# Attention scores on half-array matmuls, with K stored as one hi/lo split tile instead of two zero-padded tiles

A Trainium2 kernel in Tile, reviewed for correctness before it was run.

## The reference

~~~python
import math
import jax, jax.numpy as jnp
from jax import lax
import numpy as np
D_MODEL = 2048
BATCH = 1
SEQ = 256
DEPTH = 1
HGRN_WIDTH = D_MODEL // 2
HGRN_HEAD_DIM = 128
HGRN_HEADS = HGRN_WIDTH // HGRN_HEAD_DIM
HGRN_CHUNK = 64
ATTN_HEAD_DIM = 64
ATTN_HEADS = (D_MODEL // 2) // ATTN_HEAD_DIM
ATTN_KV_HEADS = 4
ATTN_WIDTH = ATTN_HEADS * ATTN_HEAD_DIM
KV_WIDTH = ATTN_KV_HEADS * ATTN_HEAD_DIM
WINDOW = 128
CONV_WIDTH = D_MODEL // 2
CONV_K = 3
N_BUCKETS = 32
MAX_DISTANCE = 128
ALPHA = (2.0 * DEPTH) ** 0.25
BETA = (8.0 * DEPTH) ** -0.25
LN_EPS = 1e-5
RMS_EPS = 1e-6
SPLIT_SIZES = (
    HGRN_WIDTH, HGRN_WIDTH, HGRN_WIDTH, HGRN_WIDTH,
    ATTN_WIDTH, KV_WIDTH, KV_WIDTH, ATTN_WIDTH,
    CONV_WIDTH, CONV_WIDTH, CONV_WIDTH, CONV_WIDTH,
    D_MODEL, D_MODEL, D_MODEL,
)
N_IN = sum(SPLIT_SIZES)
kernel_name = "hybrid_hgrn2_swa_sink_shortconv_gated_merge"
def layer_norm(x, g, b):
    xf = x.astype(jnp.float32)
    mu = jnp.mean(xf, axis=-1, keepdims=True)
    var = jnp.mean(jnp.square(xf - mu), axis=-1, keepdims=True)
    return ((xf - mu) * lax.rsqrt(var + LN_EPS) * g.astype(jnp.float32) + b.astype(jnp.float32)).astype(x.dtype)
def t5_bucket(dist):
    max_exact = N_BUCKETS // 2
    is_small = dist < max_exact
    logd = jnp.log(jnp.maximum(dist, 1).astype(jnp.float32) / max_exact) / math.log(MAX_DISTANCE / max_exact)
    large = max_exact + (logd * (N_BUCKETS - max_exact)).astype(jnp.int32)
    large = jnp.minimum(large, N_BUCKETS - 1)
    return jnp.where(is_small, dist, large)
def band_relative_bias(rel_bias):
    i = jnp.arange(WINDOW)[:, None]
    j = jnp.arange(2 * WINDOW)[None, :]
    rel = jnp.clip(WINDOW + i - j, 0, WINDOW - 1)
    bucket = t5_bucket(rel)
    return jnp.transpose(rel_bias[bucket], (2, 0, 1)).astype(jnp.float32)
def hgrn2_mixer(q, f_logit, inp, lb):
    bsz, t, _ = q.shape
    h, d, c = HGRN_HEADS, HGRN_HEAD_DIM, HGRN_CHUNK
    nc = t // c
    qf = jax.nn.silu(q.astype(jnp.float32)) * (d ** -0.5)
    f = lb + (1.0 - lb) * jax.nn.sigmoid(f_logit.astype(jnp.float32))
    k = 1.0 - f
    g = jnp.log(f)
    v = inp.astype(jnp.float32)
    def to_chunks(a):
        return jnp.transpose(a.reshape(bsz, nc, c, h, d), (1, 0, 3, 2, 4))
    causal = jnp.tril(jnp.ones((c, c), dtype=bool))
    def step(state, chunk):
        qc, kc, vc, gc = chunk
        b = jnp.cumsum(gc, axis=2)
        inter = jnp.einsum('bhtk,bhkv->bhtv', qc * jnp.exp(b), state)
        diff = b[:, :, :, None, :] - b[:, :, None, :, :]
        decay = jnp.exp(jnp.where(causal[None, None, :, :, None], diff, -jnp.inf))
        scores = jnp.einsum('bhtk,bhsk,bhtsk->bhts', qc, kc, decay)
        intra = jnp.einsum('bhts,bhsv->bhtv', scores, vc)
        b_end = b[:, :, -1, :]
        k_to_end = kc * jnp.exp(b_end[:, :, None, :] - b)
        new_state = jnp.exp(b_end)[..., None] * state + jnp.einsum('bhsk,bhsv->bhkv', k_to_end, vc)
        return new_state, inter + intra
    s0 = jnp.zeros((bsz, h, d, d), jnp.float32)
    _, o = lax.scan(step, s0, (to_chunks(qf), to_chunks(k), to_chunks(v), to_chunks(g)))
    return jnp.transpose(o, (1, 0, 3, 2, 4)).reshape(bsz, t, h, d)
def swa_sink_attention(q, k, v, bias, sinks):
    bsz, t, _ = q.shape
    w, dh, kvh = WINDOW, ATTN_HEAD_DIM, ATTN_KV_HEADS
    grp = ATTN_HEADS // kvh
    nb = t // w
    qb = q.reshape(bsz, nb, w, kvh, grp, dh)
    kb = k.reshape(bsz, nb, w, kvh, dh)
    vb = v.reshape(bsz, nb, w, kvh, dh)
    def with_prev(a):
        prev = jnp.concatenate([jnp.zeros_like(a[:, :1]), a[:, :-1]], axis=1)
        return jnp.concatenate([prev, a], axis=2)
    kw, vw = with_prev(kb), with_prev(vb)
    s = jnp.einsum('bnqhgd,bnkhd->bhgnqk', qb, kw).astype(jnp.float32) * (dh ** -0.5)
    s = s + bias.reshape(kvh, grp, 1, w, 2 * w)
    i = jnp.arange(w)[:, None]
    j = jnp.arange(2 * w)[None, :]
    rel = w + i - j
    band = (rel >= 0) & (rel < w)
    key_pos = jnp.arange(nb)[:, None, None] * w - w + j[None]
    mask = band[None] & (key_pos >= 0)
    s = jnp.where(mask, s, -jnp.inf)
    sink = sinks.astype(jnp.float32).reshape(kvh, grp, 1, 1, 1)
    m = jnp.maximum(jnp.max(s, axis=-1, keepdims=True), sink)
    p = jnp.exp(s - m)
    p = p / (jnp.sum(p, axis=-1, keepdims=True) + jnp.exp(sink - m))
    o = jnp.einsum('bhgnqk,bnkhd->bnqhgd', p.astype(v.dtype), vw)
    return o.reshape(bsz, t, ATTN_WIDTH)
def short_gated_conv(b_gate, c_gate, xin, conv_w):
    h = c_gate * xin
    hp = jnp.pad(h, ((0, 0), (CONV_K - 1, 0), (0, 0)))
    t = h.shape[1]
    y = conv_w[0] * hp[:, 0:t] + conv_w[1] * hp[:, 1:t + 1] + conv_w[2] * hp[:, 2:t + 2]
    return b_gate * y
def setup_inputs(seed: int = 0) -> dict:
    key = jax.random.key(seed)
    ks = jax.random.split(key, 13)
    nrm = jax.random.normal
    f32 = jnp.float32
    return {
        "x": nrm(ks[0], (BATCH, SEQ, D_MODEL), f32),
        "w_in": nrm(ks[1], (DEPTH, D_MODEL, N_IN), f32) * D_MODEL ** -0.5,
        "w_proj_hgrn": nrm(ks[2], (DEPTH, HGRN_WIDTH, D_MODEL), f32) * (HGRN_WIDTH ** -0.5 * BETA),
        "w_proj_attn": nrm(ks[3], (DEPTH, ATTN_WIDTH, D_MODEL), f32) * (ATTN_WIDTH ** -0.5 * BETA),
        "w_proj_conv": nrm(ks[4], (DEPTH, CONV_WIDTH, D_MODEL), f32) * (CONV_WIDTH ** -0.5 * BETA),
        "w_out": nrm(ks[5], (DEPTH, D_MODEL, D_MODEL), f32) * (D_MODEL ** -0.5 * BETA),
        "lb_param": nrm(ks[6], (DEPTH, HGRN_WIDTH), f32) * 0.5,
        "hgrn_norm_g": 1.0 + 0.02 * nrm(ks[7], (DEPTH, HGRN_WIDTH), f32),
        "attn_sinks": nrm(ks[8], (DEPTH, ATTN_HEADS), f32),
        "conv_w": nrm(ks[9], (DEPTH, CONV_K, CONV_WIDTH), f32) * CONV_K ** -0.5,
        "rel_bias": nrm(ks[10], (N_BUCKETS, ATTN_HEADS), f32) * 0.1,
        "ln_g": 1.0 + 0.02 * nrm(ks[11], (DEPTH, D_MODEL), f32),
        "ln_b": 0.02 * nrm(ks[12], (DEPTH, D_MODEL), f32),
    }
def reference(x, w_in, w_proj_hgrn, w_proj_attn, w_proj_conv, w_out, lb_param, hgrn_norm_g,
              attn_sinks, conv_w, rel_bias, ln_g, ln_b):
    bsz, t, _ = x.shape
    split_idx = [int(s) for s in np.cumsum(SPLIT_SIZES)[:-1]]
    lb_soft = jax.nn.softmax(lb_param.astype(jnp.float32), axis=0)
    lower_bounds = jnp.cumsum(lb_soft, axis=0) - lb_soft[0:1]
    bias = band_relative_bias(rel_bias)
    for l in range(DEPTH):
        u = x @ w_in[l]
        (a_q, a_f, a_i, a_g, b_q, b_k, b_v, b_g,
         c_b, c_c, c_x, c_g, m_a, m_b, m_c) = jnp.split(u, split_idx, axis=-1)
        o_a = hgrn2_mixer(a_q, a_f, a_i, lower_bounds[l])
        o_a = o_a * lax.rsqrt(jnp.mean(jnp.square(o_a), axis=-1, keepdims=True) + RMS_EPS)
        o_a = o_a.reshape(bsz, t, HGRN_WIDTH) * hgrn_norm_g[l].astype(jnp.float32)
        y_a = (o_a.astype(x.dtype) * jax.nn.silu(a_g)) @ w_proj_hgrn[l]
        o_b = swa_sink_attention(b_q, b_k, b_v, bias, attn_sinks[l])
        y_b = (o_b * jax.nn.silu(b_g)) @ w_proj_attn[l]
        o_c = short_gated_conv(c_b, c_c, c_x, conv_w[l])
        y_c = (o_c * jax.nn.silu(c_g)) @ w_proj_conv[l]
        merged = jax.nn.sigmoid(m_a) * y_a + jax.nn.sigmoid(m_b) * y_b + jax.nn.sigmoid(m_c) * y_c
        y = merged @ w_out[l]
        x = layer_norm(ALPHA * x + y, ln_g[l], ln_b[l])
    return x
_first_inputs = setup_inputs
def setup_inputs(seed=0):
    import zlib
    import numpy as np
    out = dict(_first_inputs(seed))
    spreads = {}
    factors = {'w_proj_attn': 2.895,
     'hgrn_norm_g': 8.0,
     'attn_sinks': 8.0,
     'rel_bias': 8.0,
     'ln_g': 2.91,
     'ln_b': 2.906}
    for name, (base, spread) in spreads.items():
        noise = np.random.default_rng([zlib.crc32(name.encode()), seed]).standard_normal(out[name].shape)
        drawn = base * np.exp(spread * noise) if base else spread * noise
        out[name] = __import__('jax').numpy.asarray(drawn.astype(out[name].dtype))
    for name, factor in factors.items():
        out[name] = (out[name] * factor).astype(out[name].dtype)
    return out
_narrow_inputs = setup_inputs
def setup_inputs(seed=0):
    out = dict(_narrow_inputs(seed))
    wider = {'hgrn_norm_g': 5.31, 'attn_sinks': 3.42, 'ln_g': 3.27, 'ln_b': 3.27}
    for name, times in wider.items():
        mean = out[name].mean()
        out[name] = (mean + times * (out[name] - mean)).astype(out[name].dtype)
    return out
_drawn_inputs = setup_inputs
def setup_inputs(seed=0):
    import zlib
    import numpy as np
    out = dict(_drawn_inputs(seed))
    spreads = {}
    factors = {}
    for name, (base, spread) in spreads.items():
        noise = np.random.default_rng([zlib.crc32(name.encode()), seed]).standard_normal(out[name].shape)
        drawn = base * np.exp(spread * noise) if base else spread * noise
        out[name] = __import__('jax').numpy.asarray(drawn.astype(out[name].dtype))
    for name, factor in factors.items():
        out[name] = (out[name] * factor).astype(out[name].dtype)
    return out
~~~

## The kernel before

This version passed the check below.

~~~python
import math
from contextlib import ExitStack
import numpy as np
import concourse.bass as bass
import concourse.tile as tile
from concourse import mybir
from concourse.masks import make_identity
F32 = mybir.dt.float32
F32R = mybir.dt.float32r
U8 = mybir.dt.uint8
AF = mybir.ActivationFunctionType
ALU = mybir.AluOpType
AX = mybir.AxisListType
P = 128
T = 256
D = 2048
KT = D // P
NC = 512
HW = 1024
HD = 128
AH = 16
DH = 64
KVH = 4
ALPHA = 2.0 ** 0.25
LN_EPS = 1e-5
RMS_EPS = 1e-6
NEG = -3.0e38
LEVELS = (4, 8, 16)
EYE, NEAR, FAR, MASKS = 0, {1: 128, 2: 192}, 320, 512
BIG = 2.0 ** 64
LN_BIG = 64.0 * math.log(2.0)
HALF = 1024
W2 = 8
WARM = 2
POOL = 512
AI, AG = 0, 2
PAIRS = (0, 1, 0, 1, 0, 1, 0, 1)
AQ, AFG, BQ, BG, BK, BV = 0, 4, 8, 12, 16, 17
CB, CC, CX, CG = 18, 22, 26, 30
def hybrid_kernel(ctx, tc, a, out):
    nc = tc.nc
    PSUM = bass.MemoryType.PSUM
    const = ctx.enter_context(tc.tile_pool(name="const", bufs=1))
    rawp = ctx.enter_context(tc.tile_pool(name="rawp", bufs=3))
    hip = ctx.enter_context(tc.tile_pool(name="hip", bufs=4))
    lop = ctx.enter_context(tc.tile_pool(name="lop", bufs=4))
    w8 = ctx.enter_context(tc.tile_pool(name="w8", bufs=12))
    sm = ctx.enter_context(tc.tile_pool(name="sm", bufs=4))
    mixers = ctx.enter_context(ExitStack())
    w4 = mixers.enter_context(tc.tile_pool(name="w4", bufs=7))
    drp = ctx.enter_context(tc.tile_pool(name="drp", bufs=1, space=bass.MemoryType.DRAM))
    accp = ctx.enter_context(tc.tile_pool(name="accp", bufs=4, space=PSUM))
    bgp = ctx.enter_context(tc.tile_pool(name="bgp", bufs=4, space=PSUM))
    def t8(shape, name, dt=F32):
        return w8.tile(shape, dt, tag="w8", name=name)
    def t4(shape, name, dt=F32):
        return w4.tile(shape, dt, tag="w4", name=name)
    def t2(shape, name, dt=F32):
        return w4.tile(shape, dt, tag="w2", name=name, bufs=W2)
    def bank(name):
        return bgp.tile([P, NC], F32, tag="bg", name=name)
    def f32(ap):
        return ap.bitcast(F32)
    xs = [t8([P, 4, 2, T], f"xs{i}", F32R) for i in range(4)]
    def split_to(dst, src):
        nc.scalar.copy(out=dst[:, :, 0], in_=src)
        nc.vector.tensor_sub(out=dst[:, :, 1], in0=src, in1=f32(dst[:, :, 0]))
    def load_x(k0, n):
        xr = t4([P, n, T], f"xr{k0}")
        nc.sync.dma_start(out=xr, in_=a["xT"][:, k0 : k0 + n])
        return xs[k0 // 4][:, k0 % 4 : k0 % 4 + n], xr
    tasks = []
    def pump(n=1):
        while n and tasks:
            try:
                next(tasks[0])
                n -= 1
            except StopIteration:
                tasks.pop(0)
    def load_granule(src):
        raw = rawp.tile([P, 2, HALF], F32, tag="raw", name="raw")
        nc.sync.dma_start(out=raw, in_=src.rearrange("p (s n) -> p s n", s=2))
        return raw
    def split_w(r, hi=None, lo=None):
        hi = hi if hi is not None else hip.tile([P, HALF], F32R, tag="hi", name="hi")
        lo = lo if lo is not None else lop.tile([P, HALF], F32R, tag="lo", name="lo")
        nc.scalar.copy(out=hi, in_=r)
        nc.vector.tensor_sub(out=lo, in0=r, in1=f32(hi))
        return hi, lo
    def first_granule(src, k0, pieces):
        raw = rawp.tile([P, 2 * HALF], F32, tag="raw", name="raw")
        loaded = []
        at = 0
        for n in pieces:
            x = load_x(k0 + at, n)
            c = slice(at * NC, (at + n) * NC)
            nc.sync.dma_start(out=raw[:, c], in_=src[:, c])
            loaded.append((x, c))
            at += n
        halves = []
        for x, c in loaded:
            split_to(*x)
            if c.start % HALF == 0:
                halves.append((hip.tile([P, HALF], F32R, tag="hi", name="hi"), lop.tile([P, HALF], F32R, tag="lo", name="lo")))
            w = slice(c.start % HALF, c.start % HALF + c.stop - c.start)
            split_w(raw[:, c], *[y[:, w] for y in halves[-1]])
        return halves
    def accumulators():
        return [accp.tile([P, NC], F32, tag="acc", name="acc") for _ in range(2)]
    def rows(acc, xk, hi, lo, ts, first, last):
        nc.tensor.matmul(out=acc, lhsT=xk[:, 0, ts], rhs=hi, start=first, stop=False)
        nc.tensor.matmul(out=acc, lhsT=xk[:, 1, ts], rhs=hi, start=False, stop=False)
        nc.tensor.matmul(out=acc, lhsT=xk[:, 0, ts], rhs=lo, start=False, stop=last)
    def columns(acc, xk, hi, lo, first, last):
        if not first:
            nc.tensor.matmul(out=acc[:, :T], lhsT=lo, rhs=xk[:, 0], start=False, stop=False)
        nc.tensor.matmul(out=acc, lhsT=hi, rhs=xk, start=first, stop=last)
        if first:
            nc.tensor.matmul(out=acc[:, :T], lhsT=lo, rhs=xk[:, 0], start=False, stop=False)
    def gemm(src, xs, n, major, first=None):
        acc = accumulators()
        per = HALF // n
        kt = src.shape[0] * 2 * per
        k = 0
        for g in range(src.shape[0]):
            if first:
                halves = first_granule(src[g], k, first[g])
            else:
                raw = load_granule(src[g])
            for s in range(2):
                hi, lo = halves[s] if first else split_w(raw[:, s])
                for j in range(per):
                    xk = xs[k // 4][:, k % 4]
                    for b in range(2):
                        c = slice(b * P, b * P + P)
                        if major == "rows":
                            w = slice(j * n, j * n + n)
                            rows(acc[b][:, :n], xk, hi[:, w], lo[:, w], c, k == 0, k == kt - 1)
                        else:
                            w = slice(j * n + b * P, j * n + b * P + P)
                            columns(acc[b], xk, hi[:, w], lo[:, w], k == 0, k == kt - 1)
                    k += 1
                pump()
        return acc
    def rows512(c, first=None):
        return gemm(a["w_rows"][c], xs, NC, "rows", first)
    def columns256(c):
        return gemm(a["w_cols"][c], xs, T, "columns")
    def total(out, acc, p=slice(0, P)):
        rest = sm.tile([P, T], F32, name="rest", bufs=3)
        nc.scalar.copy(out=rest[p], in_=acc[p, T:])
        nc.vector.tensor_add(out=out, in0=acc[p, :T], in1=rest[p])
    def swish(out, x, scale=1.0):
        nc.scalar.activation(out=out, in_=x, func=AF.Sigmoid)
        nc.vector.scalar_tensor_tensor(out=out, in0=x, scalar=scale, in1=out, op0=ALU.mult, op1=ALU.mult)
    def constants():
        c = {}
        c["ident"] = const.tile([P, P], F32, name="ident")
        make_identity(nc, c["ident"])
        one = t2([P, P], "one")
        nc.vector.memset(one, 1.0)
        c["ones"] = const.tile([P, P], F32R, name="ones")
        nc.vector.tensor_copy(out=c["ones"], in_=one)
        c["mhalf"] = const.tile([P, 8], F32, name="mhalf")
        nc.vector.memset(c["mhalf"], -0.5)
        c["lnw"] = const.tile([P, 1], F32, name="lneps")
        nc.vector.memset(c["lnw"], LN_EPS)
        c["mask"] = const.tile([P, MASKS], U8, name="mask")
        mask = t4([P, MASKS], "maskf")
        nc.sync.dma_start(out=mask, in_=a["mask"])
        nc.vector.tensor_copy(out=c["mask"], in_=mask)
        c["gn"] = const.tile([P, HW], F32, name="gn")
        nc.sync.dma_start(out=c["gn"], in_=a["hgrn_norm_g"].partition_broadcast(P))
        c["cw"] = const.tile([P, 8, 3], F32, name="cw")
        nc.sync.dma_start(out=c["cw"], in_=a["conv_w"])
        c["sink"] = const.tile([P, AH], F32, name="sink")
        nc.sync.dma_start(out=c["sink"], in_=a["attn_sinks"].partition_broadcast(P))
        c["nsink"] = const.tile([P, AH], F32, name="nsink")
        nc.vector.tensor_scalar_mul(c["nsink"], c["sink"], -1.0)
        lbp = sm.tile([P, 8], F32, name="lbp")
        nc.sync.dma_start(out=lbp, in_=a["lb_param"])
        e = sm.tile([P, 8], F32, name="lbe")
        nc.vector.tensor_sub(out=e, in0=lbp, in1=lbp)
        nc.scalar.activation(out=e, in_=e, func=AF.Exp)
        r = sm.tile([P, 8], F32, name="lbr")
        nc.vector.reciprocal(out=r, in_=e)
        nc.vector.tensor_mul(out=e, in0=e, in1=r)
        c["lb"] = const.tile([P, 8], F32, name="lb")
        nc.vector.tensor_sub(out=c["lb"], in0=e, in1=e)
        c["oml"] = const.tile([P, 8], F32, name="oml")
        nc.vector.tensor_scalar(out=c["oml"], in0=c["lb"], scalar1=-1.0, scalar2=1.0,
                                op0=ALU.mult, op1=ALU.add)
        return c
    def load_bias(c):
        rb = sm.tile([32, AH], F32, name="rb")
        nc.gpsimd.dma_start(out=rb, in_=a["rel_bias"])
        oh = t4([32, 384], "oh")
        nc.gpsimd.dma_start(out=oh, in_=a["onehot"])
        neg = t4([AH, 384], "neg")
        nc.gpsimd.dma_start(out=neg, in_=a["negmask"].partition_broadcast(AH))
        ps = bank("bias_ps")
        nc.tensor.matmul(out=ps[:AH, :384], lhsT=rb, rhs=oh, start=True, stop=True)
        nc.vector.tensor_add(out=neg, in0=ps[:AH, :384], in1=neg)
        dr = drp.tile([AH, 384], F32, name="bias_dr")
        nc.gpsimd.dma_start(out=dr, in_=neg)
        c["bias"] = dr
    def transpose_pairs(srcs, name):
        for i in range(0, len(srcs), 2):
            ps = bank(name)
            for j in range(2):
                for t in range(2):
                    o = (2 * j + t) * P
                    nc.tensor.transpose(out=ps[:, o : o + P], in_=srcs[i + j][t], identity=C["ident"])
            yield i, ps.rearrange("p (j t) -> p j t", j=2)
    def rows_out(acc, name, silu=False):
        y = t4([P, 2, NC], name)
        for t in range(2):
            if silu:
                swish(y[:, t], acc[t])
            else:
                nc.scalar.copy(out=y[:, t], in_=acc[t])
        return y
    def forget(hf, u, f, acc):
        for b in range(2):
            total(f[:, b], acc[b])
        nc.scalar.activation(out=f, in_=f, func=AF.Sigmoid)
        for b in range(2):
            h = 4 * hf + 2 * u + b
            nc.vector.tensor_scalar(out=f[:, b], in0=f[:, b], scalar1=C["oml"][:, h : h + 1],
                                    scalar2=C["lb"][:, h : h + 1], op0=ALU.mult, op1=ALU.add)
    def hgrn(hf, fk, q, v, gate):
        f, k = fk[:, 0], fk[:, 1]
        nc.vector.tensor_scalar(out=k, in0=f, scalar1=-1.0, scalar2=1.0, op0=ALU.mult, op1=ALU.add)
        yield
        ps_ = t8([P, 2, 4, T], "PS")
        pre, suf = ps_[:, 0], ps_[:, 1]
        big = t4([P, 4, T], "big")
        nc.vector.tensor_scalar(out=big, in0=f, scalar1=2.0**-32, scalar2=BIG, op0=ALU.is_lt, op1=ALU.mult)
        nc.vector.scalar_tensor_tensor(out=pre, in0=big, scalar=1.0, in1=f, op0=ALU.max, op1=ALU.mult)
        nc.scalar.activation(out=pre, in_=pre, func=AF.Ln)
        yield
        nc.vector.scalar_tensor_tensor(out=pre, in0=big, scalar=-LN_BIG / BIG, in1=pre, op0=ALU.mult, op1=ALU.add)
        nc.gpsimd.memset(suf, 0.0)
        yield
        st = t8([P, 4, 2, P], "st")
        nc.gpsimd.memset(st, 0.0)
        kp = t8([P, 2, 4, T], "kp")
        nc.gpsimd.memset(kp, 0.0)
        def near(e, dst, mask):
            hi, lo = t2([P, 512], "nh", F32R), t2([P, 512], "nl", F32R)
            nc.scalar.copy(out=hi, in_=e)
            nc.vector.tensor_sub(out=lo, in0=e, in1=f32(hi))
            yield
            ps = bank("near")
            nc.tensor.matmul(out=ps, lhsT=C["ones"], rhs=hi, start=True, stop=False)
            nc.tensor.matmul(out=ps, lhsT=C["ones"], rhs=lo, start=False, stop=True)
            r = mask.shape[-1]
            nc.vector.copy_predicated(out=dst, mask=mask, data=ps.rearrange("p (x b r) -> p x b r", x=dst.shape[1], r=r))
        for i in range(2):
            e = t2([P, 2, T], "e")
            nc.vector.tensor_mul(out=e, in0=q[:, 2 * i : 2 * i + 2], in1=k[:, 2 * i : 2 * i + 2])
            yield from near(e.rearrange("p h t -> p (h t)"), st[:, 2 * i : 2 * i + 2].rearrange("p h t (o r) -> p (h t) o r", o=1),
                 C["mask"][:, EYE : EYE + P].rearrange("p (a o r) -> p a o r", a=1, o=1).to_broadcast([P, 4, 1, P]))
            yield
        s01 = None
        for n, h in enumerate((1, 2, 4, 8, 16, 32, 64, 128)):
            nb = T // (2 * h)
            def halves(x, h=h):
                y = x.rearrange("p h t -> p (h t)").rearrange("p (b two r) -> p b two r", two=2, r=h)
                return y[:, :, 0], y[:, :, 1]
            qlo, qup = halves(q)
            klo, kup = halves(k)
            plo, pup = halves(pre)
            slo, sup = halves(suf)
            flo, fup = halves(f)
            qc = t2([P, 4, P], "qc")
            qv = qc.rearrange("p h t -> p (h t)").rearrange("p (b r) -> p b r", r=h)
            kk = kp[:, n % 2]
            if h == 1:
                nc.vector.tensor_mul(out=qv, in0=qup, in1=fup)
                kv = klo
            else:
                eu = t2([P, 512], "eu")
                el = t2([P, 512], "el")
                euv = eu.rearrange("p (b r) -> p b r", r=h)
                elv = el.rearrange("p (b r) -> p b r", r=h)
                nc.scalar.activation(out=euv, in_=pup, func=AF.Exp)
                nc.scalar.activation(out=elv, in_=slo, func=AF.Exp)
                nc.vector.tensor_mul(out=qv, in0=qup, in1=euv)
                kv = elv if h == 2 else halves(kk)[0]
                nc.vector.tensor_mul(out=kv, in0=klo, in1=elv)
            if h < 128:
                nc.vector.tensor_add(out=slo, in0=slo, in1=pup[:, :, h - 1 : h].to_broadcast([P, 4 * nb, h]))
                nc.vector.tensor_add(out=pup, in0=pup, in1=plo[:, :, h - 1 : h].to_broadcast([P, 4 * nb, h]))
            yield
            if h < 128:
                b = 64 // h
                dst = st.rearrange("p h t (b two r) -> p (h t) b two r", two=2, r=h)[:, :, :, 1]
            if h <= 2:
                for j in range(h):
                    e = t2([P, 512], "e")
                    nc.vector.tensor_mul(out=e.rearrange("p (b r) -> p b r", r=h), in0=qv,
                                         in1=kv[:, :, j : j + 1].to_broadcast([P, 4 * nb, h]))
                    yield from near(e, dst, C["mask"][:, NEAR[h] + 64 * j : NEAR[h] + 64 * j + 64]
                         .rearrange("p (a b r) -> p a b r", a=1, r=h).to_broadcast([P, 8, b, h]))
                    yield
                continue
            ps = bank("lev")
            if 32 <= h < 128:
                for hd in range(4):
                    for t in range(2):
                        for i in range(b):
                            s_ = slice(2 * h * i, 2 * h * i + h)
                            o = (2 * hd + t) * h
                            nc.tensor.matmul(out=ps[s_, o : o + h],
                                             lhsT=kk[:, hd, t * P + s_.start : t * P + s_.stop],
                                             rhs=qc[:, hd, t * 64 + i * h : t * 64 + i * h + h], start=True, stop=True)
                for i in range(b):
                    s_ = slice(2 * h * i, 2 * h * i + h)
                    nc.scalar.copy(out=dst[s_, :, i], in_=ps[s_, : 8 * h].rearrange("p (x r) -> p x r", x=8))
            elif h < 128:
                for hd in range(4):
                    for t in range(2):
                        o = (2 * hd + t) * 16
                        for i in range(4):
                            nc.tensor.matmul(out=ps[32 * i : 32 * i + 32, o : o + 16],
                                             lhsT=kk[:, hd, t * P + 32 * i : t * P + 32 * i + 32],
                                             rhs=qc[:, hd, t * 64 + 16 * i : t * 64 + 16 * i + 16],
                                             start=True, stop=True)
                for i in range(4):
                    r_ = slice(32 * i, 32 * i + 32)
                    m = (C["mask"][r_, FAR + 64 * (n - 2) + 16 * i : FAR + 64 * (n - 2) + 16 * i + 16]
                         .rearrange("p (a b r) -> p a b r", a=1, r=h).to_broadcast([32, 8, 16 // h, h]))
                    nc.vector.copy_predicated(out=dst[r_, :, 16 // h * i : 16 // h * (i + 1)], mask=m,
                                              data=ps[r_, : 8 * 16].rearrange("p (x b r) -> p x b r", x=8, r=h))
            else:
                for hd in range(4):
                    nc.tensor.matmul(out=ps[:, hd * P : hd * P + P], lhsT=kk[:, hd, 0:P], rhs=qc[:, hd],
                                     start=True, stop=True)
                s01 = t2([P, 4, P], "s01")
                nc.scalar.copy(out=s01, in_=ps.rearrange("p (h t) -> p h t", h=4))
            yield
        ss = sm.tile([P, 8], F32, name="ss")
        pvs = []
        for t in range(2):
            ps = bank("pv")
            for hd in range(4):
                c = slice(hd * P, hd * P + P)
                if t:
                    nc.tensor.matmul(out=ps[:, c], lhsT=s01[:, hd], rhs=v[:, 0, c], start=True, stop=False)
                nc.tensor.matmul(out=ps[:, c], lhsT=st[:, hd, t], rhs=v[:, t, c], start=(t == 0), stop=True)
            for hd in range(4):
                sq = sm.tile([P, P], F32, name="sq", bufs=1)
                nc.scalar.activation(out=sq, in_=ps[:, hd * P : hd * P + P], func=AF.Square,
                                     accum_out=ss[:, 4 * t + hd : 4 * t + hd + 1])
            pvs.append(ps)
            yield
        nc.vector.tensor_scalar(out=ss, in0=ss, scalar1=1.0 / HD, scalar2=RMS_EPS, op0=ALU.mult, op1=ALU.add)
        rs = sm.tile([P, 8], F32, name="rs")
        nc.gpsimd.tensor_tensor(out=rs, in0=ss, in1=C["mhalf"], op=ALU.pow)
        o = t4([P, 2, NC], "oa")
        for t in range(2):
            for hd in range(4):
                c = slice(hd * P, hd * P + P)
                nc.vector.scalar_tensor_tensor(out=o[:, t, c], in0=pvs[t][:, c], scalar=rs[:, 4 * t + hd : 4 * t + hd + 1],
                                               in1=gate[:, t, c], op0=ALU.mult, op1=ALU.mult)
        yield
        outs["a"].append(t8([P, 4, 2, T], "oa", F32R))
        for i, ps in transpose_pairs([[o[:, t, h * P : h * P + P] for t in range(2)] for h in range(4)], "oaT"):
            split_to(outs["a"][hf][:, i : i + 2], ps)
            yield
    def attn(hf, q, kz, v, gate):
        bias = t8([P, 8, 256], "bias")
        dr = C["bias"]
        nc.gpsimd.dma_start(
            out=bias, in_=bass.AP(dr.tensor, dr.offset + hf * 8 * 384, [[1, P], [384, 8], [1, 256]]))
        bias = bias.rearrange("p (two x) k -> p x two k", two=2)
        yield
        yield
        y = yb[:, 4 * hf : 4 * hf + 4]
        hh = slice(8 * hf, 8 * hf + 8)
        sink = C["sink"][:, hh].rearrange("p (two x) -> p x two", two=2)
        nsink = C["nsink"][:, hh].rearrange("p (two x) -> p x two", two=2)
        for blk in range(2):
            nk = 128 * (blk + 1)
            for g in range(2):
                xx = slice(2 * g, 2 * g + 2)
                s = t4([P, 2, 2, nk], "s")
                for x in range(2):
                    if x == 0 or blk:
                        ps = bank("sc")
                    o_ = (x * 2 * nk) % NC
                    for i, (m, n) in enumerate(((0, 0), (1, 0), (0, 1))):
                        nc.tensor.matmul(out=ps[:, o_ : o_ + 2 * nk], lhsT=q[:, 2 * g + x, m, blk * P : blk * P + P],
                                         rhs=kz[n][:, hf, :, 0:nk], start=(i == 0), stop=(i == 2))
                    if blk:
                        nc.vector.scalar_tensor_tensor(
                            out=s[:, x], in0=ps.rearrange("p (two k) -> p two k", two=2), scalar=DH**-0.5,
                            in1=bias[:, 2 * g + x, :, nk - 1 :: -1], op0=ALU.mult, op1=ALU.add)
                if not blk:
                    for x in range(2):
                        nc.vector.scalar_tensor_tensor(
                            out=s[:, x], in0=ps[:, x * 256 : x * 256 + 256].rearrange("p (two k) -> p two k", two=2),
                            scalar=DH**-0.5, in1=bias[:, 2 * g + x, :, nk - 1 :: -1], op0=ALU.mult, op1=ALU.add)
                nm = sm.tile([P, 2, 2], F32, name="nm")
                nc.vector.tensor_reduce(out=nm, in_=s, op=ALU.max, axis=AX.X, negate=True)
                nc.vector.tensor_tensor(out=nm, in0=nm, in1=nsink[:, xx], op=ALU.min)
                es = sm.tile([P, 2, 2], F32, name="es")
                nc.vector.tensor_add(out=es, in0=nm, in1=sink[:, xx])
                den = sm.tile([P, 2, 2], F32, name="den")
                nc.scalar.activation(out=es, in_=es, func=AF.Exp)
                for x in range(2):
                    for w in range(2):
                        nc.scalar.activation(out=s[:, x, w], in_=s[:, x, w], func=AF.Exp, bias=nm[:, x, w : w + 1],
                                             accum_out=den[:, x, w : w + 1])
                nc.vector.tensor_add(out=den, in0=den, in1=es)
                nc.vector.reciprocal(out=den, in_=den)
                nc.vector.tensor_mul(out=s, in0=s, in1=den.rearrange("p x (w o) -> p x w o", o=1)
                                     .to_broadcast([P, 2, 2, nk]))
                yield
                yield
                yield
                pT = [t4([P, blk + 1, NC], "pT", F32R) for _ in range(2)]
                for j in range(blk + 1):
                    ps = bank("pT")
                    for x in range(4):
                        nc.tensor.transpose(out=ps[:, x * P : x * P + P], in_=s[:, x // 2, x % 2, j * P : j * P + P],
                                            identity=C["ident"])
                    nc.scalar.copy(out=pT[0][:, j], in_=ps)
                    nc.vector.tensor_sub(out=pT[1][:, j], in0=ps, in1=f32(pT[0][:, j]))
                yield
                yield
                ps = bank("pvb")
                c = slice(hf * P, hf * P + P)
                for j in range(blk + 1):
                    for i, (m, n) in enumerate(((0, 0), (1, 0), (0, 1))):
                        nc.tensor.matmul(out=ps, lhsT=v[m][:, j, c], rhs=pT[n][:, j],
                                         start=(j == 0 and i == 0), stop=(j == blk and i == 2))
                for w in range(2):
                    r = slice(64 * w, 64 * w + 64)
                    q_ = slice(blk * P, blk * P + P)
                    nc.vector.tensor_mul(out=y[r, xx, q_], in0=ps[r].rearrange("p (x two q) -> p x two q", x=2, two=2)[:, :, w],
                                         in1=gate[r, xx, q_])
                yield
    def conv(u):
        acc = columns256(CC + u)
        h = t2([P, 2, T], "hc")
        for b in range(2):
            total(h[:, b], acc[b])
        acc = columns256(CX + u)
        y = t2([P, 2, T], "yc")
        for b in range(2):
            total(y[:, b], acc[b])
        hp = t4([P, 2, T + 2], "hp")
        nc.vector.memset(hp[:, :, 0:2], 0.0)
        nc.vector.tensor_mul(out=hp[:, :, 2:], in0=h, in1=y)
        for b in range(2):
            w = C["cw"][:, 2 * u + b]
            nc.scalar.mul(out=y[:, b], in_=hp[:, b, 0:T], mul=w[:, 0:1])
            for j in (1, 2):
                nc.vector.scalar_tensor_tensor(out=y[:, b], in0=hp[:, b, j : j + T], scalar=w[:, j : j + 1],
                                               in1=y[:, b], op0=ALU.mult, op1=ALU.add)
        acc = columns256(CG + u)
        for b in range(2):
            total(h[:, b], acc[b])
        g = t2([P, 2, T], "gc")
        swish(g, h)
        nc.vector.tensor_mul(out=y, in0=y, in1=g)
        acc = columns256(CB + u)
        for b in range(2):
            total(h[:, b], acc[b])
        nc.vector.tensor_mul(out=yc[:, 2 * u : 2 * u + 2], in0=y, in1=h)
    def block_sums(dst, x11, x12, x21, x22):
        nc.vector.tensor_add(out=dst[0], in0=x21, in1=x22)
        nc.vector.tensor_sub(out=dst[1], in0=dst[0], in1=x11)
        nc.vector.tensor_sub(out=dst[2], in0=x21, in1=x11)
        nc.vector.tensor_sub(out=dst[3], in0=x12, in1=dst[1])
    def sums_of_x():
        n = len(pairs)
        xr = rawp.tile([P, n, 2, T], F32, tag="raw", name="xr")
        for i, p in enumerate(pairs):
            nc.sync.dma_start(out=xr[:, i], in_=a["xT"][:, 2 * p : 2 * p + 2])
        sx = t8([P, 4, n, P], "sx")
        block_sums([sx[:, j] for j in range(4)], xr[:, :, 0, :P], xr[:, :, 1, :P], xr[:, :, 0, P:], xr[:, :, 1, P:])
        yield
        for i in range(0, n, 2):
            dst = t8([P, 2, 4, 2, P], "sums", F32R)
            sums.append(dst)
            for j in range(2):
                split_to(dst[:, j], sx[:, :, i + j])
            yield
    C = {}
    outs = {"a": [], "b": [], "c": []}
    warm = t2([P, NC], "warm")
    nc.vector.memset(warm, 0.0)
    ps = bank("warm")
    for _ in range(WARM):
        nc.tensor.matmul(out=ps, lhsT=warm[:, :P], rhs=warm, start=True, stop=True)
    first = ((1, 1, 2), (2, 2), (2, 2), (2, 2))
    for hf in range(2):
        v = rows_out(rows512(AI + hf, None if hf else first), "va")
        q = t4([P, 4, T], "qa")
        for u in range(2):
            acc = columns256(AQ + 2 * hf + u)
            qr = t2([P, 2, T], "qr")
            for b in range(2):
                total(qr[:, b], acc[b])
            swish(q[:, 2 * u : 2 * u + 2], qr, HD**-0.5)
        if hf == 0:
            C.update(constants())
        fk = t8([P, 2, 4, T], "fk")
        for u in range(2):
            forget(hf, u, fk[:, 0, 2 * u : 2 * u + 2], columns256(AFG + 2 * hf + u))
        gate = rows_out(rows512(AG + hf), "ga", silu=True)
        nc.gpsimd.tensor_mul(out=gate, in0=gate,
                             in1=C["gn"][:, hf * NC : hf * NC + NC].rearrange("p (o n) -> p o n", o=1)
                             .to_broadcast([P, 2, NC]))
        tasks.append(hgrn(hf, fk, q, v, gate))
    yc = t8([P, 8, T], "yc")
    conv(0)
    load_bias(C)
    acc = gemm(a["w_cols"][BV], xs, T, "rows")
    vb = t4([P, 2, 2, KVH * DH], "vb", F32R)
    vb = [vb[:, i] for i in range(2)]
    for t in range(2):
        nc.scalar.copy(out=vb[0][:, t], in_=acc[t][:, 0:T])
        nc.vector.tensor_sub(out=vb[1][:, t], in0=acc[t][:, 0:T], in1=f32(vb[0][:, t]))
    acc = columns256(BK)
    kr = t2([P, 2, T], "kr")
    kz = [t8([P, 2, 2, T], f"kz{i}", F32R) for i in range(2)]
    for b in range(2):
        nc.gpsimd.memset(f32(kz[b]), 0.0)
        total(kr[:, b], acc[b])
    for w in range(2):
        r = slice(64 * w, 64 * w + 64)
        nc.scalar.copy(out=kz[0][r, :, w], in_=kr[r])
        nc.vector.tensor_sub(out=kz[1][r, :, w], in0=kr[r], in1=f32(kz[0][r, :, w]))
    yb = t8([P, 8, T], "yb")
    for hf in range(2):
        gate = t4([P, 4, T], "gb")
        for u in range(2):
            acc = columns256(BG + 2 * hf + u)
            gr = t2([P, 2, T], "gr")
            for b in range(2):
                total(gr[:, b], acc[b])
            swish(gate[:, 2 * u : 2 * u + 2], gr)
        q = t8([P, 4, 2, T], "qb", F32R)
        for u in range(2):
            acc = columns256(BQ + 2 * hf + u)
            qr = t2([P, 2, T], "qr")
            for b in range(2):
                total(qr[:, b], acc[b])
            split_to(q[:, 2 * u : 2 * u + 2], qr)
        tasks.append(attn(hf, q, kz, vb, gate))
    pairs = [p for p in range(KT // 2) if PAIRS[p]]
    sums = []
    tasks.append(sums_of_x())
    for u in range(1, 4):
        conv(u)
    pump(100)
    mixers.close()
    mgp = ctx.enter_context(tc.tile_pool(name="mgp", bufs=1, reuse_waits="tile"))
    ms = []
    msums = []
    def turn(m, d):
        dst = t8([P, 4, 2, T], "m", F32R)
        ms.append(dst)
        if d % 2 == 0:
            msums.append(t8([P, 2, 4, 2, P], "msums", F32R))
        for i, ps in transpose_pairs([[m[:, t, c * P : c * P + P] for t in range(2)] for c in range(4)], "mT"):
            split_to(dst[:, i : i + 2], ps)
            if PAIRS[2 * d + i // 2]:
                raw = mgp.tile([P, 2, T], F32, tag="u", name="mraw")
                nc.scalar.copy(out=raw, in_=ps)
                sx = mgp.tile([P, 4, P], F32, tag="one", name="sx")
                block_sums([sx[:, j] for j in range(4)], raw[:, 0, :P], raw[:, 1, :P], raw[:, 0, P:], raw[:, 1, P:])
                split_to(msums[d // 2][:, d % 2], sx)
            yield
    def pair_of_groups(src, x, sums, raw_first, spare):
        p1, p2, p6, p7 = [accp.tile([P, NC], F32, tag="acc", name=f"p{i}") for i in (1, 2, 6, 7)]
        p5, p3, p4, px = [bgp.tile([P, NC], F32, tag="bg", name=f"p{i}") for i in (5, 3, 4, 8)]
        begun = set()
        def product(ps, x, hi, lo, last):
            begins = id(ps) not in begun
            begun.add(id(ps))
            nc.tensor.matmul(out=ps, lhsT=x[0], rhs=hi, start=begins, stop=False)
            nc.tensor.matmul(out=ps, lhsT=x[1], rhs=hi, start=False, stop=False)
            nc.tensor.matmul(out=ps, lhsT=x[0], rhs=lo, start=False, stop=last)
        def block(k, t):
            return [x[k // 4][:, k % 4, i, t * P : t * P + P] for i in range(2)]
        last = KT // 2 - 1
        final = max(p for p in range(KT // 2) if not PAIRS[p])
        for p in range(KT // 2):
            raw = rawp.tile([P, 4, NC], F32, tag="raw", name="raw")
            nc.sync.dma_start(out=raw, in_=src[p].rearrange("p (s n) -> p s n", s=4))
            flat = raw.rearrange("p s n -> p (s n)")
            if not PAIRS[p]:
                for s in range(2):
                    hi, lo = split_w(flat[:, s * HALF : s * HALF + HALF])
                    k = 2 * p + s
                    for c in (slice(0, NC), slice(NC, HALF)):
                        second = (c.start == 0) == (s == 0)
                        for t in (1, 0):
                            ps = ((p2, p3), (p4, px))[t][second]
                            product(ps, block(k, t), hi[:, c], lo[:, c], p == final and s == 1 and ps is px)
                    pump()
                continue
            w = t8([P, 4, NC], "w")
            nc.vector.tensor_sub(out=w[:, 0:2], in0=raw[:, 0:1].to_broadcast([P, 2, NC]), in1=raw[:, 1::2])
            nc.vector.tensor_sub(out=w[:, 2], in0=raw[:, 3], in1=w[:, 0])
            nc.vector.tensor_sub(out=w[:, 3], in0=raw[:, 2], in1=w[:, 2])
            hi, lo = split_w(flat[:, NC : 3 * NC])
            hi2 = hip.tile([P, HALF], F32R, tag="hi", name="hi")[:, :NC]
            lo2 = lop.tile([P, HALF], F32R, tag="lo", name="lo")[:, :NC]
            split_w(flat[:, 3 * NC :], hi2, lo2)
            i = pairs.index(p)
            hw, lw = [t8([P, 4, NC], name, F32R) if i % 2 and n < spare else
                      mgp.tile([P, 4, NC], F32R, tag=name, name=name) for n, name in enumerate(("hw", "lw"))]
            split_w(w, hw, lw)
            sx = [[sums[i // 2][:, i % 2, j, m] for m in range(2)] for j in range(4)]
            k = 2 * p
            end = p == last
            whole = [(p1, block(k, 0), hi[:, :NC], lo[:, :NC]), (p2, block(k + 1, 0), hi[:, NC:], lo[:, NC:])]
            summed = [(p6, sx[1], hw[:, 2], lw[:, 2]), (p7, sx[2], hw[:, 1], lw[:, 1]), (p5, sx[0], hw[:, 0], lw[:, 0])]
            rest = [(p3, sx[3], hi2, lo2), (p4, block(k + 1, 1), hw[:, 3], lw[:, 3])]
            for n, y in enumerate(whole + summed + rest if raw_first or end else summed + rest[::-1] + whole):
                product(*y, end)
                if n in (2, 5):
                    pump()
        y = [mgp.tile([P, 2, NC], F32, tag="sg", name="sg", bufs=2) for _ in range(2)]
        u = mgp.tile([P, NC], F32, tag="u", name="u")
        one = mgp.tile([P, NC], F32, tag="one", name="one")
        nc.scalar.copy(out=one, in_=p1)
        nc.vector.tensor_add(out=y[0][:, 0], in0=p2, in1=one)
        nc.vector.tensor_add(out=u, in0=p6, in1=one)
        nc.vector.tensor_add(out=y[0][:, 1], in0=p7, in1=u)
        nc.vector.tensor_add(out=y[1][:, 0], in0=p5, in1=u)
        nc.vector.tensor_add(out=y[1][:, 1], in0=p5, in1=y[0][:, 1])
        nc.vector.tensor_add(out=y[1][:, 1], in0=px, in1=y[1][:, 1])
        nc.vector.tensor_add(out=y[1][:, 0], in0=p3, in1=y[1][:, 0])
        nc.vector.tensor_add(out=y[0][:, 1], in0=p4, in1=y[0][:, 1])
        return y
    merged = [mgp.tile([P, 2, NC], F32, tag="merged", name="merged", bufs=4) for _ in range(4)]
    mix = {"b": yb, "c": yc}
    for n, (wp, br) in enumerate((("w_proj_hgrn", "a"), ("w_proj_attn", "b"), ("w_proj_conv", "c"))):
        if n:
            for i in range(2):
                outs[br].append(t8([P, 4, 2, T], "o" + br, F32R))
                split_to(outs[br][i], mix[br][:, 4 * i : 4 * i + 4])
        for half in range(2):
            sg = pair_of_groups(a["w_gate"][2 * n + half], xs, sums, n > 0, 2 if n else 1)
            for y in sg:
                nc.scalar.activation(out=y, in_=y, func=AF.Sigmoid)
            if br == "c" and half:
                tasks.extend(turn(merged[d], d) for d in range(2))
            for j in range(2):
                d = 2 * half + j
                acc = gemm(a[wp][d], outs[br], NC, "rows")
                for t in range(2):
                    if n:
                        nc.vector.tensor_mul(out=sg[j][:, t], in0=acc[t], in1=sg[j][:, t])
                        nc.vector.tensor_add(out=merged[d][:, t], in0=merged[d][:, t], in1=sg[j][:, t])
                    else:
                        nc.vector.tensor_mul(out=merged[d][:, t], in0=acc[t], in1=sg[j][:, t])
                if br == "c" and half:
                    tasks.append(turn(merged[d], d))
    xr = [t8([P, D], f"xres{t}") for t in range(2)]
    z = xr
    for t in range(2):
        nc.scalar.dma_start(out=xr[t], in_=a["x"][t * P : t * P + P])
    lg, lb = t8([P, D], "lg"), t8([P, D], "lbt")
    nc.scalar.dma_start(out=lg, in_=a["ln_g"].partition_broadcast(P))
    nc.scalar.dma_start(out=lb, in_=a["ln_b"].partition_broadcast(P))
    stats = [sm.tile([P, 8, 6], F32, name=f"stats{t}", bufs=1) for t in range(2)]
    def residual(t, c, acc):
        nc.vector.scalar_tensor_tensor(out=z[t][:, c], in0=xr[t][:, c], scalar=ALPHA, in1=acc,
                                       op0=ALU.mult, op1=ALU.add)
        for at in range(c.start, c.stop, T):
            nc.vector.bn_stats(out=stats[t][:, at // T], in_=z[t][:, at : at + T])
    def layer_norm(t):
        mv = sm.tile([P, 2], F32, name="mv")
        nc.vector.bn_aggr(out=mv, in_=stats[t])
        neg = sm.tile([P, 1], F32, name="nmean")
        nc.vector.tensor_scalar_mul(neg, mv[:, 0:1], -1.0)
        rstd = sm.tile([P, 1], F32, name="rstd")
        nc.scalar.activation(out=rstd, in_=mv[:, 1:2], func=AF.Sqrt, bias=C["lnw"])
        nc.vector.reciprocal(out=rstd, in_=rstd)
        pools = [slice(0, POOL // 2), slice(POOL // 2, POOL)]
        for c in pools:
            nc.scalar.activation(out=z[t][:, c], in_=z[t][:, c], func=AF.Identity, bias=neg)
            nc.gpsimd.tensor_mul(out=z[t][:, c], in0=z[t][:, c], in1=lg[:, c])
        step = (D - POOL) // 3
        for c in pools[:1] + [slice(at, at + step) for at in range(POOL, D, step)] + pools[1:]:
            y = z[t][:, c]
            if c in pools:
                nc.scalar.mul(out=y, in_=y, mul=rstd)
                nc.gpsimd.tensor_add(out=y, in0=y, in1=lb[:, c])
            else:
                nc.vector.scalar_tensor_tensor(out=y, in0=y, scalar=mv[:, 0:1], in1=lg[:, c],
                                               op0=ALU.subtract, op1=ALU.mult)
                nc.vector.scalar_tensor_tensor(out=y, in0=y, scalar=rstd, in1=lb[:, c], op0=ALU.mult, op1=ALU.add)
            (nc.scalar if c in pools else nc.sync).dma_start(out=out[t * P : t * P + P, c], in_=y)
    acc = gemm(a["w_out"][2], ms, NC, "rows")
    for t in range(2):
        residual(t, slice(2 * NC, 3 * NC), acc[t])
    y = pair_of_groups(a["w_out2"][0], ms, msums, False, 0)
    for n in range(2):
        for t in range(2):
            residual(t, slice(n * NC, n * NC + NC), y[n][:, t])
    parts = []
    for g in range(4):
        raw = load_granule(a["w_out"][3, g])
        for s in range(2):
            if g >= 2:
                parts.append(split_w(raw[:, s]))
            else:
                if s == 0:
                    h8, l8 = t8([P, 2, HALF], "h8", F32R), t8([P, 2, HALF], "l8", F32R)
                parts.append(split_w(raw[:, s], h8[:, s], l8[:, s]))
    for t, at, n in ((0, 0, NC), (1, 0, T), (1, T, T)):
        acc = accp.tile([P, NC], F32, tag="acc", name="acc")[:, :n]
        for k in range(KT):
            hi, lo = parts[k // 2]
            w = slice(k % 2 * NC + at, k % 2 * NC + at + n)
            rows(acc, ms[k // 4][:, k % 4], hi[:, w], lo[:, w], slice(t * P, t * P + P), k == 0, k == KT - 1)
        residual(t, slice(3 * NC + at, 3 * NC + at + n), acc)
        if at + n == NC:
            layer_norm(t)
def _weights(w, n):
    k, m = w.shape
    per = 2 * HALF // n
    return np.ascontiguousarray(
        w.reshape(k // (P * per), per, P, m // n, n).transpose(3, 0, 2, 1, 4)
    ).reshape(m // n, k // (P * per), P, 2 * HALF)
def _w_in(w):
    segment = lambda at, width: w[:, at : at + width]
    in_rows = [segment(2048, HW), segment(3072, HW)]
    in_cols = [segment(0, HW), segment(1024, HW), _paired(segment(4096, HW)), _paired(segment(5632, HW)),
               segment(5120, 256), segment(5376, 256), segment(6656, 4 * HW)]
    return (np.concatenate([_weights(x, NC) for x in in_rows]), np.concatenate([_weights(x, T) for x in in_cols]),
            _quads(segment(10752, 3 * D)))
def _quads(w):
    k, m = w.shape
    blocks = w.reshape(k // (2 * P), 2, P, m // (2 * NC), 2, NC).transpose(3, 0, 1, 4, 2, 5)
    order = [blocks[:, :, i, j] for i, j in ((0, 1), (0, 0), (1, 0), (1, 1))]
    return np.ascontiguousarray(np.stack(order, 3)).reshape(m // (2 * NC), k // (2 * P), P, 4 * NC)
def _paired(w):
    k = w.shape[0]
    return w.reshape(k, 2, 2, 4, DH).transpose(0, 1, 3, 2, 4).reshape(k, HW)
def _shape_constants():
    n_buckets, max_distance = 32, 128
    dist = np.arange(128)
    exact = n_buckets // 2
    logd = (np.log(np.maximum(dist, 1).astype(np.float32) / np.float32(exact))
            / np.float32(math.log(max_distance / exact))).astype(np.float32)
    large = exact + (logd * np.float32(n_buckets - exact)).astype(np.int32)
    bucket = np.where(dist < exact, dist, np.minimum(large, n_buckets - 1))
    onehot = np.zeros((32, 384), np.float32)
    negmask = np.full((384,), NEG, np.float32)
    for r in range(128):
        onehot[bucket[r], 127 + r] = 1.0
        negmask[127 + r] = 0.0
    mask = np.zeros((P, MASKS), np.float32)
    mask[:, EYE : EYE + P] = np.eye(P)
    for c in range(64):
        for h in (1, 2):
            for j in range(h):
                mask[2 * h * (c // h) + j, NEAR[h] + 64 * j + c] = 1
        for n, h in enumerate(LEVELS):
            b = c // h
            mask[2 * h * b : 2 * h * b + h, FAR + 64 * n + c] = 1
    return onehot, negmask, mask
def kernel(**inputs):
    import concourse.bacc as bacc
    from concourse.bass_utils import run_bass_kernel_spmd
    i = {k: np.asarray(v) for k, v in inputs.items()}
    onehot, negmask, mask = _shape_constants()
    x = np.ascontiguousarray(i["x"][0])
    w_rows, w_cols, w_gate = _w_in(i["w_in"][0])
    arrays = {
        "x": x,
        "xT": np.ascontiguousarray(x.T.reshape(KT, P, T).transpose(1, 0, 2)),
        "w_rows": w_rows,
        "w_cols": w_cols,
        "w_gate": w_gate,
        "w_proj_hgrn": _weights(i["w_proj_hgrn"][0], NC),
        "w_proj_attn": _weights(_paired(i["w_proj_attn"][0].T).T, NC),
        "w_proj_conv": _weights(i["w_proj_conv"][0], NC),
        "w_out": _weights(i["w_out"][0], NC),
        "w_out2": _quads(i["w_out"][0][:, : 2 * NC]),
        "lb_param": np.ascontiguousarray(i["lb_param"][0].reshape(8, P).T),
        "hgrn_norm_g": np.ascontiguousarray(i["hgrn_norm_g"][0]),
        "attn_sinks": np.ascontiguousarray(i["attn_sinks"][0]),
        "conv_w": np.ascontiguousarray(i["conv_w"][0].reshape(3, 8, P).transpose(2, 1, 0)),
        "rel_bias": np.ascontiguousarray(i["rel_bias"]),
        "ln_g": np.ascontiguousarray(i["ln_g"][0]),
        "ln_b": np.ascontiguousarray(i["ln_b"][0]),
        "onehot": onehot,
        "negmask": negmask,
        "mask": mask,
    }
    nc = bacc.Bacc("TRN2", target_bir_lowering=False, num_devices=1)
    aps = {
        k: nc.dram_tensor(f"in_{k}", v.shape, mybir.dt.from_np(v.dtype), kind="ExternalInput").ap()
        for k, v in arrays.items()
    }
    out = nc.dram_tensor("out", (T, D), F32, kind="ExternalOutput").ap()
    with tile.TileContext(nc) as tc, ExitStack() as ctx:
        hybrid_kernel(ctx, tc, aps, out)
    r = run_bass_kernel_spmd(nc, [{f"in_{k}": v for k, v in arrays.items()}], core_ids=[0])
    return r.results[0]["out"].reshape(1, T, D)
~~~

## The change

The score product no longer multiplies against a K tile padded with zeros for the other head of the pair. Each of the two heads that share a 128-partition block now gets its own 64-row matmul, on partitions 0–63 or 64–127, which writes its own `nk` columns of the score bank. K is held once, as a hi/lo pair produced by `split_to`. This removes two memsets, four half-partition operations and one 8 KiB slot, and streams no zero rows.

~~~diff
--- before.py
+++ after.py
@@ -390,10 +390,13 @@
                     if x == 0 or blk:
                         ps = bank("sc")
                     o_ = (x * 2 * nk) % NC
                     for i, (m, n) in enumerate(((0, 0), (1, 0), (0, 1))):
-                        nc.tensor.matmul(out=ps[:, o_ : o_ + 2 * nk], lhsT=q[:, 2 * g + x, m, blk * P : blk * P + P],
-                                         rhs=kz[n][:, hf, :, 0:nk], start=(i == 0), stop=(i == 2))
+                        for w in range(2):
+                            r = slice(64 * w, 64 * w + 64)
+                            nc.tensor.matmul(out=ps[:, o_ + w * nk : o_ + w * nk + nk],
+                                             lhsT=q[r, 2 * g + x, m, blk * P : blk * P + P],
+                                             rhs=kz[r, hf, n, 0:nk], start=(i == 0), stop=(i == 2))
                     if blk:
                         nc.vector.scalar_tensor_tensor(
                             out=s[:, x], in0=ps.rearrange("p (two k) -> p two k", two=2), scalar=DH**-0.5,
                             in1=bias[:, 2 * g + x, :, nk - 1 :: -1], op0=ALU.mult, op1=ALU.add)
@@ -526,16 +529,12 @@
         nc.scalar.copy(out=vb[0][:, t], in_=acc[t][:, 0:T])
         nc.vector.tensor_sub(out=vb[1][:, t], in0=acc[t][:, 0:T], in1=f32(vb[0][:, t]))
     acc = columns256(BK)
     kr = t2([P, 2, T], "kr")
-    kz = [t8([P, 2, 2, T], f"kz{i}", F32R) for i in range(2)]
+    kz = t8([P, 2, 2, T], "kz", F32R)
     for b in range(2):
-        nc.gpsimd.memset(f32(kz[b]), 0.0)
         total(kr[:, b], acc[b])
-    for w in range(2):
-        r = slice(64 * w, 64 * w + 64)
-        nc.scalar.copy(out=kz[0][r, :, w], in_=kr[r])
-        nc.vector.tensor_sub(out=kz[1][r, :, w], in0=kr[r], in1=f32(kz[0][r, :, w]))
+    split_to(kz, kr)
     yb = t8([P, 8, T], "yb")
     for hf in range(2):
         gate = t4([P, 4, T], "gb")
         for u in range(2):
~~~

## The check

The check is the build for the chip, then a run in the instruction-level simulator with its race detector on. The run must end, and the outputs must be finite and agree with the reference within bounds. The ways it can end:

A. it passes
B. a data race: two accesses to the same memory (SBUF, PSUM or DRAM) that nothing orders, a PSUM bank conflict among them
C. a semaphore race: a wait that different increments can meet, or an increment or clear that is not ordered with a wait and can change what the wait sees
D. deadlock or hang: instructions wait on each other for ever, whether the build finds the cycle, the simulator stops, or the run times out
E. NaN or inf turns up in an output or on the way
F. wrong values: finite, but they differ from the reference by more than the check allows
G. a read of memory that was never written or still holds another tile's data, or an access out of bounds
H. the build refuses the kernel: no space, an operand or instruction that the hardware rules do not allow, or a check of the builder such as low-precision accumulation
I. the chip stops the program with an error

## The review, before the run

**PSUM accumulation in the score bank (least trusted).** The old loop issued three matmuls over one region of `2 * nk` columns: one `start`, two accumulates. The new loop has `w` inside `i`, so two accumulation groups are open together in one bank. Both use `start=(i == 0)`.

The Trainium skill's PSUM page says that a start matmul clears the written bits of the whole 2 KiB bank over the quadrants it writes, not just its own columns. A matmul without start then overwrites wherever the bit is clear. The output is `ps[:, ...]`, so all four quadrants are involved.

Trace for `blk = 1`, `nk = 256`, `o_ = 0`:
- i=0, w=0, start: columns 0–255 hold q_hi·k_hi, and their bits are set.
- i=0, w=1, start: all bits of the bank are cleared, columns 256–511 are written, and only those bits are set.
- i=1, w=0, no start: the bits of columns 0–255 are clear, so q_lo·k_hi **overwrites** q_hi·k_hi.
- i=1, w=1: accumulates correctly.
- i=2: both halves accumulate.

Head w=1 ends correct. Head w=0 ends as q_lo·k_hi + q_hi·k_lo, which is only the rounding residue of the float32r split.

For `blk = 0`, `nk = 128`, x=0 uses columns 0–255 and x=1 uses 256–511. The same loss occurs in columns 0–127 and 256–383. The start for x=1 also clears the bits of x=0, but that group has already finished, so its data stays.

Nothing repairs the order. All six matmuls are on the tensor engine, in program order, in one tile.

**Size of the error.** Under `_paired`, w=0 covers heads 0–3 and 8–11. Their scaled scores have spread near 1, and they become nearly zero before the bias is added. The softmax stays finite, but its weights are wrong. Sinks are spread widely, so heads with a large positive sink contribute little. Those with a negative sink pass the wrong weights through `w_proj_attn`, which is scaled by 2.895. The final error should be far above fp32-level bounds.

**Row tiles.** The w=0 and w=1 matmuls sit in different row groups and write one bank back to back. The skill's PSUM page reports that different row tiles writing one bank × quadrant at once raise a collision on silicon. No other part of this kernel does that. A checker that modelled it would report a bank conflict. Tile does keep same-bank accesses in one tensor in order, and these are on one engine.

**K layout.** `kz = t8([P, 2, 2, T], "kz", F32R)` is now [partition, hf, hi/lo, key]. `split_to(kz, kr)` fills `[:, :, 0]` and `[:, :, 1]` from a [P, 2, T] source, so every byte is written. `kz[r, hf, n, 0:nk]` indexes it consistently. Dropping the memset is safe because no zero rows are read.

**Operand rules.** `q[r, ...]` and `kz[r, ...]` start at the same partition, 0 or 64, with 64 rows each. Both are float32r, and each output of 128 or 256 columns stays within one bank. The build should accept them.

**Other orderings.** `total` writes `kr`, `split_to` reads it, and the matmuls read `kz`; Tile orders all of these. The vector engine reads `ps` after the last matmul of the bank.

**Slots.** The w8 ring loses one long-lived tile (`kz0` and `kz1` become `kz`), so pressure among its 12 slots falls. Bank use under tag `bg` is unchanged. No new deadlock path appears.

**NaN and unwritten reads.** All columns read from `ps` have been written: `2 * nk` = 512 for blk 1, and 2 × 256 for blk 0. Masked entries keep the -3e38 bias, and the max subtraction keeps the exponent bounded.

Chances: A 4%, B 6%, C 0%, D 1%, E 1%, F 80%, G 2%, H 5%, I 1%.

Forecast: F

## The result

The version failed with a data race.

~~~text
PsumBankConflict: PSUM bank conflict (core 0): PE WRITE(sc_3239) and the earlier PE WRITE(sc_3239) both use PSUM bank 4, partitions 0-31, and nothing orders them: the earlier instruction is PE instruction #1928 and engine PE is only synchronized with PE instructions through #1863. PSUM collision: two Tensor Engine matmuls from different row tiles (stationary operands at SBUF partitions 0 and 64, tiling mode 64x128) write the same PSUM bank quadrant (partitions 0-127 and 0-127) without ordering. The PE array runs different row tiles of one tiling mode concurrently; on trn2 this is NRT error 1004 (PSUM_COLLISION) at 4 or more fp32 columns per matmul and silently wrong sums at 1-2 columns. Order the two with a semaphore wait, or put them on different banks. (neuron-cc's scheduler fences such pairs, in a pass concourse does not run; Tile serializes the accesses to each PSUM bank.)
Prior Instruction I-3240 :  PE Matmult out=[dt.float32@sc_3239_set:[[512, 128], [1, 128]]] in=[dt.float32r@kz_2695_set:[[1024, 64], [1, 128]], dt.float32r@qb_2978_set:[[2048, 64], [1, 128]]] start_tensor_calc=True stop_tensor_calc=False tile_size=(64, 128) tile_position=(0, 0) 
Current Instruction I-3241 :  PE Matmult out=[dt.float32@sc_3239_set+128:[[512, 128], [1, 128]]] in=[dt.float32r@kz_2695_set+65536:[[1024, 64], [1, 128]], dt.float32r@qb_2978_set+131072:[[2048, 64], [1, 128]]] start_tensor_calc=True stop_tensor_calc=False tile_size=(64, 128) tile_position=(64, 0) 
~~~

## The repair

A later version passed the same check. Against the failing version:

~~~diff
--- before.py
+++ after.py
@@ -386,25 +386,18 @@
             for g in range(2):
                 xx = slice(2 * g, 2 * g + 2)
                 s = t4([P, 2, 2, nk], "s")
+                ps = [bank("sc") for _ in range(2)]
                 for x in range(2):
-                    if x == 0 or blk:
-                        ps = bank("sc")
-                    o_ = (x * 2 * nk) % NC
-                    for i, (m, n) in enumerate(((0, 0), (1, 0), (0, 1))):
+                    for m, n in ((0, 0), (1, 0), (0, 1)):
                         for w in range(2):
                             r = slice(64 * w, 64 * w + 64)
-                            nc.tensor.matmul(out=ps[:, o_ + w * nk : o_ + w * nk + nk],
+                            nc.tensor.matmul(out=ps[w][:, x * nk : x * nk + nk],
                                              lhsT=q[r, 2 * g + x, m, blk * P : blk * P + P],
-                                             rhs=kz[r, hf, n, 0:nk], start=(i == 0), stop=(i == 2))
-                    if blk:
-                        nc.vector.scalar_tensor_tensor(
-                            out=s[:, x], in0=ps.rearrange("p (two k) -> p two k", two=2), scalar=DH**-0.5,
-                            in1=bias[:, 2 * g + x, :, nk - 1 :: -1], op0=ALU.mult, op1=ALU.add)
-                if not blk:
-                    for x in range(2):
-                        nc.vector.scalar_tensor_tensor(
-                            out=s[:, x], in0=ps[:, x * 256 : x * 256 + 256].rearrange("p (two k) -> p two k", two=2),
-                            scalar=DH**-0.5, in1=bias[:, 2 * g + x, :, nk - 1 :: -1], op0=ALU.mult, op1=ALU.add)
+                                             rhs=kz[r, hf, n, 0:nk], start=(m + n == 0), stop=(n == 1))
+                for w in range(2):
+                    nc.vector.scalar_tensor_tensor(
+                        out=s[:, :, w], in0=ps[w][:, : 2 * nk].rearrange("p (x k) -> p x k", x=2), scalar=DH**-0.5,
+                        in1=bias[:, xx, w, nk - 1 :: -1], op0=ALU.mult, op1=ALU.add)
                 nm = sm.tile([P, 2, 2], F32, name="nm")
                 nc.vector.tensor_reduce(out=nm, in_=s, op=ALU.max, axis=AX.X, negate=True)
                 nc.vector.tensor_tensor(out=nm, in0=nm, in1=nsink[:, xx], op=ALU.min)
~~~

## Why

**The fault.** The change turns one full-array score matmul into two half-array matmuls:

`for w in range(2):`
`r = slice(64 * w, 64 * w + 64)`
`nc.tensor.matmul(out=ps[:, o_ + w * nk : o_ + w * nk + nk],`

The operands `q[r, ...]` and `kz[r, ...]` start at partition 0 for w=0 and at partition 64 for w=1. These are two row tiles of the PE array. Both write all 128 output partitions of the same `bank("sc")`, in different columns.

**Which pair the tool caught.** Both instructions write 128 columns, so `nk` is 128 and `blk` is 0. The outputs lie at offsets 0 and 128, so `o_` is 0 and x is 0. Both have `start_tensor_calc=True`, so `i` is 0. The `kz` offsets are 0 and 65536. A `kz` row has 1024 elements, so 65536 is partition 64, and hf and n are 0. The `qb` offsets are 0 and 131072. With rows of 2048 elements this is again partition 64, and 2g + x is 0. The pair is therefore w=0 and w=1 of hf=0, blk=0, g=0, x=0, i=0.

**Why nothing orders them.** I-3240 and I-3241 have consecutive ids and are consecutive matmuls of the loop. No other engine's work lies between them in the loop, so no dependency on another engine calls for a wait there. The message puts the earlier matmul at #1928, while PE is synchronized with itself only through #1863. Issue order does not count as ordering here, because the array runs different row tiles of one tiling mode concurrently. Disjoint columns do not help, because the conflict is per bank and quadrant.

The earlier version was free of this. Its stationary operand spanned all 128 partitions and `kz` was zero-padded, so each score matmul used all the rows.

**A second fault behind the first.** The two accumulation groups also interleave in one bank. The w=1 start clears the written bits of w=0, so the i=1 matmul of w=0 would overwrite instead of add. The run stopped before any comparison of values, so the effect is not run.

**The repair.** The curing lines are `ps = [bank("sc") for _ in range(2)]` and `out=ps[w][:, x * nk : x * nk + nk]`. Each score tile `ps[w]` now receives matmuls from one row tile only, so adjacent score matmuls of different row tiles go to different banks. This removes the conflict itself and does not merely silence the check.

The same lines remove the second fault. In each bank the x=0 group issues all three matmuls before the x=1 group starts. The later start clears bits of a finished group and leaves its data alone.

The single loop `for w in range(2):` around `scalar_tensor_tensor` follows from the new layout, since one bank now holds both x of one head half. `start=(m + n == 0), stop=(n == 1)` gives the same flags as before and cures nothing.

**Lesser repairs.** A wait between the two matmuls, which the message also offers, would leave the bit clearing in place (not run). Making `w` the outer loop would finish one group before the next starts, but the two row tiles would still meet in one bank (not run).

**Not settled.** The message says that Tile serializes accesses to each bank, yet no wait stood between these two. The evidence does not show why.

## On a chip

Yes. The Trainium skill's page on PSUM reports, as measured, that two row tiles of one tiling mode writing one bank and quadrant at once raise error 1004 at four or more fp32 columns, and these matmuls write 128 or 256. The same page's rule for the written bits means that the w=0 scores would also be wrong even if the writes were ordered.

## The review in hindsight

The review found the hazard and chose another letter. Its paragraph on row tiles says that the w=0 and w=1 matmuls "sit in different row groups and write one bank back to back", and that a checker which modelled this "would report a bank conflict". It then gave B 6% and F 80%.

The step that went wrong is: "Tile does keep same-bank accesses in one tensor in order, and these are on one engine." That took program order on PE as ordering between row tiles. The rule it had just cited concerns row tiles that run at once on that one engine, so being on one engine does not settle it. `lhsT=q[r, 2 * g + x, m, blk * P : blk * P + P]`, with `r` at 0 and then 64 on consecutive trips into one `ps`, already showed two row tiles with no other engine's work between them.

It also did not weigh which fault would come first. The race detector stopped at the first pair of score matmuls, before any outputs are compared. The trace of the written bits follows the documented rule, but no run confirmed it.

## What to carry to other kernels

When a matmul is split by stationary start partition, give each row tile its own PSUM bank. Neither program order on the PE queue nor disjoint columns separates two row tiles of one tiling mode in one bank and quadrant. When accumulation groups share a bank, also check whether a later start falls inside an unfinished group. In this kernel a bank per row tile, with each group finished before the next starts in its bank, removed both; a wait between the row tiles would leave the second in place.
